# Finer-grained overlap at two points: the memory-input load with its sum of squares, and the softmax maxima and exponentials of the causal attention

A Trainium2 kernel in raw Bass, reviewed for correctness before it was run.

## The reference

~~~python
import jax, jax.numpy as jnp
from jax import lax
import numpy as np
D_MODEL = 1024
BATCH = 1
SEQ = 256
DEPTH = 2
N_A = DEPTH // 2
N_B = DEPTH - N_A
N_DENSE = (DEPTH + 1) // 2
N_MOE = DEPTH // 2
N_MEM = 256
M_HEADS = 4
M_HEAD_DIM = 64
M_W = M_HEADS * M_HEAD_DIM
A_HEADS = 4
A_QK_DIM = 96
A_V_DIM = 192
A_CHUNK = 64
A_QK_W = A_HEADS * A_QK_DIM
A_V_W = A_HEADS * A_V_DIM
A_IN = 2 * A_QK_W + 2 * A_V_W + 2 * A_HEADS + M_W
MIX_A = A_V_W + M_W
B_HEADS = 6
Q_LORA = 384
KV_LORA = 256
QK_NOPE = 128
QK_ROPE = 64
V_HEAD = 128
B_QK_HEAD = QK_NOPE + QK_ROPE
B_IN = Q_LORA + M_W
MIX_B = B_HEADS * V_HEAD + M_W
ROPE_THETA = 10000.0
Q_BLOCK = 128
D_FF = 3584
N_EXPERTS = 8
TOP_K = 2
EPS = 1e-6
kernel_name = "yoco_mlstm_mla_memory_moe_block"
def rms_norm(x, g):
    xf = x.astype(jnp.float32)
    y = xf * lax.rsqrt(jnp.mean(xf * xf, axis=-1, keepdims=True) + EPS)
    return (y * g.astype(jnp.float32)).astype(x.dtype)
def rope_angles(positions):
    inv = 1.0 / (ROPE_THETA ** (jnp.arange(0, QK_ROPE, 2, dtype=jnp.float32) / QK_ROPE))
    ang = positions.astype(jnp.float32)[..., None] * inv
    return jnp.cos(ang), jnp.sin(ang)
def apply_rope(x, cos, sin):
    x1, x2 = jnp.split(x.astype(jnp.float32), 2, axis=-1)
    return jnp.concatenate([x1 * cos - x2 * sin, x2 * cos + x1 * sin], axis=-1).astype(x.dtype)
def memory_kv(mem, norm_g, w_kv):
    B, M, _ = mem.shape
    kv = rms_norm(mem, norm_g) @ w_kv
    k, v = jnp.split(kv, 2, axis=-1)
    return k.reshape(B, M, M_HEADS, M_HEAD_DIM), v.reshape(B, M, M_HEADS, M_HEAD_DIM)
def memory_attention(q, mem_k, mem_v, q_g, k_g):
    B, S = q.shape[:2]
    q = rms_norm(q, q_g)
    k = rms_norm(mem_k, k_g)
    s = jnp.einsum('bshd,bmhd->bhsm', q, k).astype(jnp.float32) * (M_HEAD_DIM ** -0.5)
    p = jax.nn.softmax(s, axis=-1).astype(mem_v.dtype)
    return jnp.einsum('bhsm,bmhd->bshd', p, mem_v).reshape(B, S, M_W)
def mlstm_chunkwise(q, k, v, i_pre, f_pre):
    B, S, H, dk = q.shape
    dv = v.shape[-1]
    L = A_CHUNK
    NC = S // L
    f32 = jnp.float32
    def chunk(t):
        return t.astype(f32).reshape(B, NC, L, H, -1).transpose(0, 3, 1, 2, 4)
    def chunk_gate(t):
        return t.astype(f32).reshape(B, NC, L, H).transpose(0, 3, 1, 2)
    qc = chunk(q)
    kc = chunk(k) * (dk ** -0.5)
    vc = chunk(v)
    ig = chunk_gate(i_pre)
    lf = jax.nn.log_sigmoid(chunk_gate(f_pre))
    g = jnp.cumsum(lf, axis=-1)
    g_last = g[..., -1]
    w_loc = g_last[..., None] - g + ig
    m_loc = jnp.max(w_loc, axis=-1)
    e_loc = jnp.exp(w_loc - m_loc[..., None])
    C_loc = jnp.einsum('bhcld,bhcle->bhcde', vc * e_loc[..., None], kc)
    n_loc = jnp.einsum('bhcl,bhcle->bhce', e_loc, kc)
    def step(carry, xs):
        C, n, m = carry
        Cl, nl, ml, gl = xs
        m_new = jnp.maximum(gl + m, ml)
        a = jnp.exp(gl + m - m_new)
        b = jnp.exp(ml - m_new)
        C_new = a[..., None, None] * C + b[..., None, None] * Cl
        n_new = a[..., None] * n + b[..., None] * nl
        return (C_new, n_new, m_new), (C, n, m)
    init = (jnp.zeros((B, H, dv, dk), f32), jnp.zeros((B, H, dk), f32), jnp.zeros((B, H), f32))
    xs = (jnp.moveaxis(C_loc, 2, 0), jnp.moveaxis(n_loc, 2, 0),
          jnp.moveaxis(m_loc, 2, 0), jnp.moveaxis(g_last, 2, 0))
    _, (C_prev, n_prev, m_prev) = lax.scan(step, init, xs)
    C_prev = jnp.moveaxis(C_prev, 0, 2)
    n_prev = jnp.moveaxis(n_prev, 0, 2)
    m_prev = jnp.moveaxis(m_prev, 0, 2)
    a_log = g + m_prev[..., None]
    causal = jnp.tril(jnp.ones((L, L), dtype=bool))
    d_log = jnp.where(causal, g[..., :, None] - g[..., None, :] + ig[..., None, :], -jnp.inf)
    m_t = jnp.maximum(a_log, jnp.max(d_log, axis=-1))
    inter = jnp.exp(a_log - m_t)
    P = jnp.exp(d_log - m_t[..., None]) * jnp.einsum('bhctd,bhcsd->bhcts', qc, kc)
    num = inter[..., None] * jnp.einsum('bhcde,bhcte->bhctd', C_prev, qc) \
        + jnp.einsum('bhcts,bhcsd->bhctd', P, vc)
    den = inter * jnp.einsum('bhce,bhcte->bhct', n_prev, qc) + jnp.sum(P, axis=-1)
    h = num / jnp.maximum(jnp.abs(den), jnp.exp(-m_t))[..., None]
    return h.transpose(0, 2, 3, 1, 4).reshape(B, S, H, dv)
def mlstm_layer(x, norm_g, w_in, gate_bias, head_g, w_out, mem_k, mem_v, mq_g, mk_g):
    B, S, _ = x.shape
    proj = rms_norm(x, norm_g) @ w_in
    offs = [A_QK_W, 2 * A_QK_W, 2 * A_QK_W + A_V_W, 2 * A_QK_W + 2 * A_V_W,
            2 * A_QK_W + 2 * A_V_W + 2 * A_HEADS]
    q, k, v, o, ifg, mq = jnp.split(proj, offs, axis=-1)
    ifg = ifg + gate_bias
    i_pre, f_pre = ifg[..., :A_HEADS], ifg[..., A_HEADS:]
    hm = mlstm_chunkwise(q.reshape(B, S, A_HEADS, A_QK_DIM), k.reshape(B, S, A_HEADS, A_QK_DIM),
                         v.reshape(B, S, A_HEADS, A_V_DIM), i_pre, f_pre).astype(x.dtype)
    hm = rms_norm(hm, head_g.reshape(A_HEADS, A_V_DIM)).reshape(B, S, A_V_W)
    hm = hm * jax.nn.sigmoid(o)
    mo = memory_attention(mq.reshape(B, S, M_HEADS, M_HEAD_DIM), mem_k, mem_v, mq_g, mk_g)
    return x + jnp.concatenate([hm, mo], axis=-1) @ w_out
def shared_latent_kv(h, kv_norm, w_dkv, kv_a_norm, w_ukv, k_head_g, cos, sin):
    B, S, _ = h.shape
    z = rms_norm(h, kv_norm) @ w_dkv
    c_kv, k_rope = z[..., :KV_LORA], z[..., KV_LORA:]
    kv = (rms_norm(c_kv, kv_a_norm) @ w_ukv).reshape(B, S, B_HEADS, QK_NOPE + V_HEAD)
    k_nope, v = kv[..., :QK_NOPE], kv[..., QK_NOPE:]
    k = jnp.concatenate([k_nope, jnp.broadcast_to(k_rope[:, :, None, :], (B, S, B_HEADS, QK_ROPE))], axis=-1)
    k = rms_norm(k, k_head_g)
    k = jnp.concatenate([k[..., :QK_NOPE],
                         apply_rope(k[..., QK_NOPE:], cos[:, :, None], sin[:, :, None])], axis=-1)
    return k, v
def causal_block_attention(q, k, v):
    B, S, H, dq = q.shape
    scale = dq ** -0.5
    qt = q.transpose(0, 2, 1, 3)
    kt = k.transpose(0, 2, 1, 3)
    vt = v.transpose(0, 2, 1, 3)
    local_mask = jnp.tril(jnp.ones((Q_BLOCK, Q_BLOCK), dtype=bool))
    outs = []
    for blk in range(S // Q_BLOCK):
        start = blk * Q_BLOCK
        end = start + Q_BLOCK
        s = jnp.einsum('bhqd,bhkd->bhqk', qt[:, :, start:end], kt[:, :, :end]).astype(jnp.float32) * scale
        mask = jnp.concatenate([jnp.ones((Q_BLOCK, start), dtype=bool), local_mask], axis=1)
        p = jax.nn.softmax(jnp.where(mask, s, -jnp.inf), axis=-1).astype(v.dtype)
        outs.append(jnp.einsum('bhqk,bhkd->bqhd', p, vt[:, :, :end]))
    return jnp.concatenate(outs, axis=1)
def mla_layer(x, norm_g, w_in, q_a_g, w_uq, q_head_g, w_out, k_sh, v_sh, cos, sin,
              mem_k, mem_v, mq_g, mk_g):
    B, S, _ = x.shape
    proj = rms_norm(x, norm_g) @ w_in
    cq, mq = proj[..., :Q_LORA], proj[..., Q_LORA:]
    q = (rms_norm(cq, q_a_g) @ w_uq).reshape(B, S, B_HEADS, B_QK_HEAD)
    q = rms_norm(q, q_head_g)
    q = jnp.concatenate([q[..., :QK_NOPE],
                         apply_rope(q[..., QK_NOPE:], cos[:, :, None], sin[:, :, None])], axis=-1)
    att = causal_block_attention(q, k_sh, v_sh).reshape(B, S, B_HEADS * V_HEAD)
    mo = memory_attention(mq.reshape(B, S, M_HEADS, M_HEAD_DIM), mem_k, mem_v, mq_g, mk_g)
    return x + jnp.concatenate([att, mo], axis=-1) @ w_out
def swiglu(h, w_gate_up, w_down):
    g, u = jnp.split(h @ w_gate_up, 2, axis=-1)
    return (jax.nn.silu(g) * u) @ w_down
def moe_ffn(h, router, w_gate_up, w_down):
    B, S, D = h.shape
    t = h.reshape(B * S, D)
    logits = (t @ router).astype(jnp.float32)
    top_v, top_i = lax.top_k(logits, TOP_K)
    gates = jax.nn.softmax(top_v, axis=-1)
    combine = jnp.sum(jax.nn.one_hot(top_i, N_EXPERTS, dtype=jnp.float32) * gates[..., None], axis=1)
    out = jnp.zeros_like(t)
    for e in range(N_EXPERTS):
        out = out + combine[:, e:e + 1].astype(t.dtype) * swiglu(t, w_gate_up[e], w_down[e])
    return out.reshape(B, S, D)
def setup_inputs(seed: int = 0) -> dict:
    key = jax.random.key(seed)
    ks = iter(jax.random.split(key, 40))
    f32 = jnp.float32
    def w(shape, fan_in):
        return jax.random.normal(next(ks), shape, f32) * (fan_in ** -0.5)
    def gain(shape):
        return 1.0 + 0.02 * jax.random.normal(next(ks), shape, f32)
    x = jax.random.normal(next(ks), (BATCH, SEQ, D_MODEL), f32)
    mem = jax.random.normal(next(ks), (BATCH, N_MEM, D_MODEL), f32)
    offset = jax.random.randint(next(ks), (BATCH, 1), 0, 4096, dtype=jnp.int32)
    positions = jnp.arange(SEQ, dtype=jnp.int32)[None, :] + offset
    i_bias = 0.1 * jax.random.normal(next(ks), (N_A, A_HEADS), f32)
    f_bias = 3.0 + 0.1 * jax.random.normal(next(ks), (N_A, A_HEADS), f32)
    return {
        "x": x, "mem": mem, "positions": positions,
        "a_norm": gain((N_A, D_MODEL)),
        "a_w_in": w((N_A, D_MODEL, A_IN), D_MODEL),
        "a_gate_bias": jnp.concatenate([i_bias, f_bias], axis=-1),
        "a_head_norm": gain((N_A, A_V_W)),
        "a_w_out": w((N_A, MIX_A, D_MODEL), MIX_A),
        "b_norm": gain((N_B, D_MODEL)),
        "b_w_in": w((N_B, D_MODEL, B_IN), D_MODEL),
        "b_q_a_norm": gain((N_B, Q_LORA)),
        "b_w_uq": w((N_B, Q_LORA, B_HEADS * B_QK_HEAD), Q_LORA),
        "b_q_head_norm": gain((N_B, B_QK_HEAD)),
        "b_w_out": w((N_B, MIX_B, D_MODEL), MIX_B),
        "kv_norm": gain((D_MODEL,)),
        "w_dkv": w((D_MODEL, KV_LORA + QK_ROPE), D_MODEL),
        "kv_a_norm": gain((KV_LORA,)),
        "w_ukv": w((KV_LORA, B_HEADS * (QK_NOPE + V_HEAD)), KV_LORA),
        "k_head_norm": gain((B_QK_HEAD,)),
        "mem_norm": gain((DEPTH, D_MODEL)),
        "mem_w_kv": w((DEPTH, D_MODEL, 2 * M_W), D_MODEL),
        "mem_q_norm": gain((DEPTH, M_HEAD_DIM)),
        "mem_k_norm": gain((DEPTH, M_HEAD_DIM)),
        "ffn_norm": gain((DEPTH, D_MODEL)),
        "dense_w_gate_up": w((N_DENSE, D_MODEL, 2 * D_FF), D_MODEL),
        "dense_w_down": w((N_DENSE, D_FF, D_MODEL), D_FF),
        "moe_router": w((N_MOE, D_MODEL, N_EXPERTS), D_MODEL),
        "moe_w_gate_up": w((N_MOE, N_EXPERTS, D_MODEL, 2 * D_FF), D_MODEL),
        "moe_w_down": w((N_MOE, N_EXPERTS, D_FF, D_MODEL), D_FF),
    }
def reference(x, mem, positions,
              a_norm, a_w_in, a_gate_bias, a_head_norm, a_w_out,
              b_norm, b_w_in, b_q_a_norm, b_w_uq, b_q_head_norm, b_w_out,
              kv_norm, w_dkv, kv_a_norm, w_ukv, k_head_norm,
              mem_norm, mem_w_kv, mem_q_norm, mem_k_norm,
              ffn_norm, dense_w_gate_up, dense_w_down,
              moe_router, moe_w_gate_up, moe_w_down):
    cos, sin = rope_angles(positions)
    k_sh = v_sh = None
    if N_A == 0:
        k_sh, v_sh = shared_latent_kv(x, kv_norm, w_dkv, kv_a_norm, w_ukv, k_head_norm, cos, sin)
    for l in range(DEPTH):
        mem_k, mem_v = memory_kv(mem, mem_norm[l], mem_w_kv[l])
        if l < N_A:
            x = mlstm_layer(x, a_norm[l], a_w_in[l], a_gate_bias[l], a_head_norm[l], a_w_out[l],
                            mem_k, mem_v, mem_q_norm[l], mem_k_norm[l])
        else:
            j = l - N_A
            x = mla_layer(x, b_norm[j], b_w_in[j], b_q_a_norm[j], b_w_uq[j], b_q_head_norm[j], b_w_out[j],
                          k_sh, v_sh, cos, sin, mem_k, mem_v, mem_q_norm[l], mem_k_norm[l])
        hf = rms_norm(x, ffn_norm[l])
        if l % 2 == 0:
            x = x + swiglu(hf, dense_w_gate_up[l // 2], dense_w_down[l // 2])
        else:
            x = x + moe_ffn(hf, moe_router[l // 2], moe_w_gate_up[l // 2], moe_w_down[l // 2])
        if l == N_A - 1:
            k_sh, v_sh = shared_latent_kv(x, kv_norm, w_dkv, kv_a_norm, w_ukv, k_head_norm, cos, sin)
    return x
_drawn_inputs = setup_inputs
def setup_inputs(seed=0):
    import zlib
    import numpy as np
    out = dict(_drawn_inputs(seed))
    spreads = {}
    factors = {'b_norm': 4.135,
     'b_q_a_norm': 4.108,
     'b_q_head_norm': 5.347,
     'kv_norm': 8.0,
     'kv_a_norm': 4.057,
     'k_head_norm': 4.126,
     'mem_norm': 4.159,
     'mem_q_norm': 8.0,
     'mem_k_norm': 5.479}
    for name, (base, spread) in spreads.items():
        noise = np.random.default_rng([zlib.crc32(name.encode()), seed]).standard_normal(out[name].shape)
        drawn = base * np.exp(spread * noise) if base else spread * noise
        out[name] = __import__('jax').numpy.asarray(drawn.astype(out[name].dtype))
    for name, factor in factors.items():
        out[name] = (out[name] * factor).astype(out[name].dtype)
    return out
~~~

## The kernel before

This version passed the check below.

Parts that the change does not touch are left out, as marked.

~~~python
from contextlib import ExitStack
import numpy as np
import concourse.bass as bass
from concourse import mybir
ALU = mybir.AluOpType
ACT = mybir.ActivationFunctionType
AX = mybir.AxisListType
F32 = mybir.dt.float32
FR = mybir.dt.float32r
I32 = mybir.dt.int32
U32 = mybir.dt.uint32
P = 128
EPS = 1e-6
SLOTS = 6
SLOT = 2048
POOL_COLS = 384
CUTS = 3
CAP = 128
NEG = -float(2.0 ** 100)
ROPE_THETA = 10000.0
def build(nc, T, out):
    SEQ, D = T["x"].shape[1:]
    NT = SEQ // P
    KD = D // P
    NMEM = T["mem"].shape[1]
    AH = T["a_gate_bias"].shape[1] // 2
    AV = T["a_head_norm"].shape[1] // AH
    MH, MD = 4, T["mem_q_norm"].shape[1]
    MW = MH * MD
    AIN = T["a_w_in"].shape[2]
    AQ = (AIN - 2 * AH * AV - 2 * AH - MW) // (2 * AH)
    QL = T["b_q_a_norm"].shape[1]
    KVL = T["kv_a_norm"].shape[0]
    QKH = T["b_q_head_norm"].shape[1]
    BH = T["b_w_uq"].shape[2] // QKH
    ROPE = T["w_dkv"].shape[1] - KVL
    NOPE = QKH - ROPE
    VH = T["w_ukv"].shape[1] // BH - NOPE
    FF = T["dense_w_down"].shape[1]
    NE = T["moe_router"].shape[2]
    KF = FF // P
    HR = ROPE // 2
    assert NT == 2 and KD == 8 and NMEM == SEQ and MW == 256 and AH == 4 and BH == 6 and NOPE == P and VH == P
    PASSES = -(-SEQ // CAP)
# ... lines 45 to 53 left out
    HD = D // 2
# ... lines 55 to 61 left out
    FB = 2 * P
    NB = FF // FB
    PER = 3 * NB
    KH = KD // 2
    W = 2 * FB
    FFN = [("gu", 0, 0), ("gu", 0, 1)]
# ... lines 68 to 88 left out
    NS = len(stream)
# ... lines 90 to 102 left out
    BASE_FILLS = fills
    EXPERT_FILLS = 32 * PER // SLOTS
    assert place[FFN0] == 0
    with ExitStack() as ctx:
        def sb(name, shape, dt=F32):
            return ctx.enter_context(nc.sbuf_tensor(name, shape, dt))
        sems = {}
        def S(name):
            if name not in sems:
                sems[name] = ctx.enter_context(nc.semaphore(name))
            return sems[name]
        PS = ctx.enter_context(nc.psum_tensor("PS", [P, 8, 512], F32))
# ... lines 115 to 133 left out
        NG = 7 * KD + avw // P + QL // P + KVL // P + 4
# ... lines 135 to 169 left out
        VW = AV + 1
# ... lines 171 to 203 left out
        PT = carve(0, BH, 384)
# ... lines 205 to 209 left out
        g1row = arena[0:1, o:o + D]; o += D
        xe_ = slice(0, CAP)
        yhi, ylo = xhi[:, :, P:2 * P], xlo[:, :, P:2 * P]
        NC = (PASSES + 1) * NE
# ... lines 214 to 227 left out
        G = sb("G", [P, NT, P], FR)
        NORMS = ["mem", "x0", "mk0", "mk1", "mq0", "hm", "x1", "x2", "ckv", "cq", "mq1", "kh", "qh", "x3"]
# ... lines 230 to 232 left out
        nview = {
            "mem": (memS, memS, D), "x0": (xres[:, :, :], xn[:, :, :], D),
            "mk0": (nat(kS[:, 0], MD), None, MD), "mk1": (nat(kS[:, 1], MD), None, MD),
            "mq0": (nat(mqS, MD), None, MD), "hm": (nat(mix[:, :, 0:avw], AV), None, AV),
            "x1": (xres[:, :, :], xn[:, :, :], D), "x2": (xres[:, :, :], xn[:, :, :], D),
            "ckv": (zS[:, :, 0:KVL], None, KVL), "cq": (cqS, None, QL), "mq1": (nat(mqS1, MD), None, MD),
            "kh": (kF, None, QKH), "qh": (qF, None, QKH), "x3": (xres[:, :, :], xn[:, :, :], D),
        }
        LATE = ("x1", "x2", "x3")
        OWN_SUMS = ("mem", "x0", "x1", "x2", "kh", "qh", "x3")
# ... lines 243 to 276 left out
        TR = [
            ("mem", memS, 0, [(memT[:, 0], "mem0"), (memT[:, 1], "mem1")]),
            ("x0", xn, 4, [(xT, "a_norm")]),
            ("mix0", mix, 0, [(xT, "head")]),
# ... lines 281 to 287 left out
        UNITS = [(kind, t, g) for kind in ("kv", "q") for t in range(NT) for g in range(BH // 2)]
        UNITS = [(kind, t, g, u % 4) for u, (kind, t, g) in enumerate(UNITS)]
        KQT = [(full[:, 2 * g:2 * g + 2, :], n, 0) for a, b in ((kTn, kTr), (qTn, qTr))
               for full, n in ((a, P), (b, ROPE)) for g in range(BH // 2)]
        KQT = [(dst, n, u % 8) for u, (dst, n, _) in enumerate(KQT)]
        PTB = [6, 7, 0, 1, 2]
        REST = range(2, NB - 2, 2)
# ... lines 295 to 300 left out
        def hcols(b, nt):
            return slice(0, SEQ) if nt == NT else slice(b % 2 * P, b % 2 * P + P)
        def cuts_before(i):
            return 0 if i is None else PER
# ... lines 305 to 307 left out
            return FFN0 if i is None else NS
        def cut_item(b):
            return [n for n in (3 * b + 1, 3 * b + 2) if n < PER]
        def k_gain(name, g, k):
            if g is None or (g == "head" and k >= avw // P):
                return None
            return gains[:, gcol[g] + k:gcol[g] + k + 1]
        def through(name):
            return item[name] + 1
        @block.sync
        def _(sp):
            def fill_big(h, view):
                k, n = view.shape[1:]
                sp.dma_start(ring[:, h * SLOT:h * SLOT + k * n].rearrange("p (k n) -> p k n", k=k), view).then_inc(S(f"slot_full{h}"), 16)
            def fill_ffn(h, gu, dn, n):
                for view, k, ks, ns in ffn_parts(gu, dn, n):
                    dst = ring[:, h * SLOT:(h + 1) * SLOT].rearrange("p (k n) -> p k n", k=k)
                    sp.dma_start(dst[:, ks, ns], view).then_inc(S(f"slot_full{h}"), 16)
            sp.dma_start(memS, mem_d.rearrange("(t p) d -> p t d", p=P)).then_inc(S("mem_in"), 16)
            sp.dma_start(xres[:, :, :], x_d.rearrange("(t p) d -> p t d", p=P)).then_inc(S("x_in"), 16)
            for name, v in (("a_norm", T["a_norm"][0]), ("b_norm", T["b_norm"][0]), ("kv_norm", T["kv_norm"]),
                            ("mem0", T["mem_norm"].rearrange("l d -> (l d)")), ("ffn0", T["ffn_norm"].rearrange("l d -> (l d)")),
                            ("head", T["a_head_norm"][0]), ("q_a", T["b_q_a_norm"][0]), ("kv_a", T["kv_a_norm"])):
                k = v.shape[0] // P
                sp.dma_start(grow[gcol[name]:gcol[name] + k, :], v.rearrange("(k p) -> k p", p=P)).then_inc(S("gain_in"), 16)
            for name, v in (("memq0", T["mem_q_norm"]), ("memk0", T["mem_k_norm"])):
                for h in range(2):
                    sp.dma_start(grow[gcol[name]:gcol[name] + 2, h * MD:(h + 1) * MD], v).then_inc(S("gain_in"), 16)
            sp.dma_start(hrow[:, 0:QKH], T["k_head_norm"].rearrange("(a n) -> a n", a=1)).then_inc(S("gain_in"), 16)
            sp.dma_start(hrow[:, QKH:2 * QKH], T["b_q_head_norm"]).then_inc(S("gain_in"), 16)
            fill_big(place[0], stream[0][1])
            gb = T["a_gate_bias"].rearrange("a n -> n a")
            sp.dma_start(bias_i[:, :], gb[0:AH]).then_inc(S("bias_in"), 16)
            sp.dma_start(bias_f[:, :], gb[AH:2 * AH]).then_inc(S("bias_in"), 16)
            for n in (1, 2):
                fill_big(place[n], stream[n][1])
            sp.dma_start(posi[:, :], T["positions"][0].rearrange("(t p) -> p t", p=P),
                         allow_slow_non_contiguous=True).then_inc(S("pos_in"), 16)
            sp.dma_start(router[:, :, :], rows(T["moe_router"][0])).then_inc(S("router_in"), 16)
            for n, (name, view) in enumerate(stream):
                if n < 3:
                    continue
                for m in before_it[n]:
                    if stream[m][1] is None:
                        sp.wait_ge(S("lows"), m - FFN0 + 1)
                        sp.wait_ge(S("pool_lows"), m - FFN0 + 1)
                    else:
                        sp.wait_ge(S("through"), m + 1)
                if view is None:
                    fill_ffn(place[n], T["dense_w_gate_up"][0], T["dense_w_down"][0], n - FFN0)
                else:
                    fill_big(place[n], view)
            def load_experts(p, first=0):
                with sp.Fori(first, NE) as e:
                    gu = T["moe_w_gate_up"][0][bass.ds(e, 1), :, :].rearrange("e d n -> (e d) n")
                    dn = T["moe_w_down"][0][bass.ds(e, 1), :, :].rearrange("e d n -> (e d) n")
                    i = e if p is None else p * NE + e
                    for n in range(PER):
                        sp.wait_ge(S("lows"), i * PER + (PER + n - SLOTS + 1))
                        sp.wait_ge(S("pool_lows"), i * PER + (PER + n - SLOTS + 1))
                        fill_ffn((E0 + n) % SLOTS, gu, dn, n)
            for n in range(PER):
                if n < SLOTS:
                    sp.wait_ge(S("through"), occupant[(E0 + n) % SLOTS] + 1)
                else:
                    sp.wait_ge(S("lows"), PER + n - SLOTS + 1)
                    sp.wait_ge(S("pool_lows"), PER + n - SLOTS + 1)
                fill_ffn((E0 + n) % SLOTS, T["moe_w_gate_up"][0][0], T["moe_w_down"][0][0], n)
                if n == SLOTS - 1:
                    sp.dma_start(g1row, T["ffn_norm"][1:2]).then_inc(S("g1_in"), 16)
            load_experts(None, 1)
            sp.wait_ge(S("routed"), 1)
            passes = sp.value_load(cnt_i[0:1, 0:1], min_val=1, max_val=PASSES)
            with sp.If(passes > 1):
                with sp.Fori(1, passes) as p:
                    load_experts(p)
            for t in range(NT):
                sp.wait_ge(S("x_final"), t + 1)
                sp.dma_start(out[0].rearrange("(t p) d -> p t d", p=P)[:, t], xres[:, t]).then_inc(S("stored"), 16)
            sp.wait_ge(S("stored"), 16 * NT)
        @block.gpsimd
        def _(pool):
# ... lines 390 to 397 left out
            def rstd_of(name):
# ... lines 399 to 404 left out
                pool.tensor_tensor(rstd[:, e % 2, 0:g], meansq[:, e % 2, 0:g], nhalf[:, 0:g], ALU.pow).then_inc(S("rstds"), 1)
            rstd_of("mem")
            rstd_of("x0")
            pool.memset(mask_kq[:, :], 0.0).then_inc(c, 1)
# ... lines 409 to 424 left out
            for j in range(HR):
                last = pool.memset(invf[:, j:j + 1], float(inv[j]))
            last.then_inc(S("freqs"), 1)
            rstd_of("hm")
# ... lines 429 to 460 left out
            swiglu(0)
            with pool.Fori(1, passes * NE) as i:
                swiglu(i)
        @block.scalar
        def _(act):
            def square(name):
                e, (v, dst, w) = nidx[name], nview[name]
                if e > 1:
                    act.wait_ge(S("rstds"), e - 1)
                if name not in OWN_SUMS:
                    if squares_no[name] > 1:
                        act.wait_ge(S("sums"), e)
                    nc.scalar.activation(sq_of(name), v, ACT.Square, scale=float(w) ** -0.5).then_inc(S("squares"), 1)
                    return
                n = groups(name) * w
                junk = {"mem": arena[:, 2048:2048 + n], "kh": whi[:, 0:2, :].rearrange("p a b -> p (a b)")[:, 0:n],
                        "qh": wlo[:, 0:2, :].rearrange("p a b -> p (a b)")[:, 0:n]}.get(name, xflat)
                for g in range(groups(name)):
                    if name in LATE:
                        act.wait_ge(S("x_sum"), NT * LATE.index(name) + g + 1)
                    last = nc.scalar.activation(junk[:, g * w:(g + 1) * w], v[:, g], ACT.Square, scale=float(w) ** -0.5, accum_out=sums(name)[:, g:g + 1])
                last.then_inc(S("sums"), 1)
            def y_high():
                nc.scalar.activation(yhi, PS[:, 4:6, :].rearrange("p a (k n) -> p (a k) n", n=P), ACT.Copy,
                                     scale=gate[:, 0:1]).then_inc(S("y_high"), 1)
            def x_high(i):
                act.wait_ge(S("gathered"), i + 1)
                nc.scalar.activation(xhi[:, :, xe_], PS[:, 6:8, :].rearrange("p a (k n) -> p (a k) n", n=CAP),
                                     ACT.Copy).then_inc(S("xhi_ready"), 1)
            def hi_of(i, n, r=None):
                const = items_before(i) + n - CUTS + 1
                if n >= CUTS or not early(i):
                    act.wait_ge(S("through"), count(i, PER, r, 3, const))
                h = ((E0 if i is not None else 0) + n) % SLOTS
                base = filled_at[FFN0 + n] if i is None else BASE_FILLS[h] + 32 * (n // SLOTS + 1)
                act.wait_ge(S(f"slot_full{h}"), count(i, EXPERT_FILLS, r, 16, base))
                nc.scalar.activation(whi[:, n % CUTS, :], ring[:, h * SLOT:(h + 1) * SLOT], ACT.Copy).then_inc(S("highs"), 1)
# ... lines 498 to 532 left out
                            last = nc.scalar.activation(dst[:, k, :], PS[:, bank + b, (k % 2) * SEQ:(k % 2 + 1) * SEQ], ACT.Copy,
                                                        scale=1.0 if s is None else s)
                    last.then_inc(S("evicted_even"), 1)
            def mem_softmax(l, bank):
                for t in range(NT):
                    for h in range(MH):
                        if t == 0 and h == 0:
                            act.wait_ge(S("mem_max"), l + 1)
                        c = t * MH + h
                        last = nc.scalar.activation(mP[:, t, h], PS[:, bank + 2 * t + h % 2, (h // 2) * 256:(h // 2 + 1) * 256],
                                                    ACT.Exp, bias=sbias[:, c:c + 1], scale=float(MD) ** -0.5,
                                                    accum_out=ssum[:, c:c + 1])
                last.then_inc(S("mem_exp"), 1)
            def mem_turned(l, tb):
                for b in range(2):
                    act.wait_ge(S("mem_pt"), 4 * l + 2 * b + 1)
                    nc.scalar.activation(mPT[:, b, 0:2].rearrange("p h m q -> p (h m q)"), PS[:, tb + 2 * b, :],
                                         ACT.Copy).then_inc(S("mem_pt_even"), 1)
            act.wait_ge(S("mem_in"), 16)
            square("mem")
            act.wait_ge(S("x_in"), 16)
            square("x0")
            act.wait_ge(S("gains"), 2)
            evict("mem")
            evict("x0")
            for l in range(2):
                act.wait_ge(S("through"), through(f"memkv{l}"))
                act.wait_ge(S("transposed"), 4)
                nc.scalar.activation(kS[:, l], PS[:, 2 * l:2 * l + 2, 0:MW], ACT.Copy).then_inc(S("kS"), 1)
                nc.scalar.activation(memv[:, l], PS[:, 2 * l:2 * l + 2, MW:2 * MW], ACT.Copy).then_inc(S("memv"), 1)
            act.wait_ge(S("kS"), 2)
            square("mk0")
            square("mk1")
            act.wait_ge(S("through"), through("gmq"))
            act.wait_ge(S("bias_in"), 32)
            nc.scalar.activation(gi, PS[0:AH, 4, 0:SEQ], ACT.Identity, bias=bias_i[:, :]).then_inc(S("gate_in"), 1)
            nc.scalar.activation(gf, PS[0:AH, 4, SEQ:2 * SEQ], ACT.Identity, bias=bias_f[:, :]).then_inc(S("gate_in"), 1)
# ... lines 570 to 579 left out
            last.then_inc(S("qT"), 1)
            for half in range(2):
                act.wait_ge(S("through"), through(f"o{half}"))
                for t in range(NT):
                    last = nc.scalar.activation(og[:, t, half * hv:(half + 1) * hv], PS[:, (6, 0)[half] + t, 0:hv], ACT.Sigmoid)
                last.then_inc(S("og"), 1)
            act.wait_ge(S("gate_m"), 1)
# ... lines 587 to 624 left out
            for u, (kind, t, g, bank) in enumerate(UNITS):
# ... lines 626 to 634 left out
                else:
                    dst = qF.rearrange("p (t h) n -> p t h n", t=NT)[:, t, 2 * g:2 * g + 2]
                    nc.scalar.activation(dst, PS[:, bank, 0:2 * QKH].rearrange("p (h n) -> p h n", h=2), ACT.Copy)
                    if u == 6:
                        act.wait_ge(S("rstds"), nidx["qh"] - 1)
                    for h in range(2):
                        c = t * BH + 2 * g + h
                        last = nc.scalar.activation(wlo[:, 0:2, :].rearrange("p a b -> p (a b)")[:, c * QKH:(c + 1) * QKH],
                                                    PS[:, bank, h * QKH:(h + 1) * QKH], ACT.Square, scale=float(QKH) ** -0.5,
                                                    accum_out=sums("qh")[:, c:c + 1])
                last.then_inc(S("sums" if u == 11 else "unit_out"), 1)
                if u == 2:
                    mem_softmax(1, 4)
                if u == 5:
                    mem_turned(1, 4)
                    act.wait_ge(S("unit_out"), 6)
                    act.wait_ge(S("k_rope_in"), 1)
                    square("kh")
            for u, (dst, rws, bank) in enumerate(KQT):
                if u % 2 == 0:
                    act.wait_ge(S("kq_t"), u + 1)
                    nc.scalar.activation(dst, PS[0:rws, bank, :].rearrange("p (h s) -> p h s", h=2), ACT.Copy).then_inc(S("kq_even"), 1)
            act.wait_ge(S("att_max"), 1)
            for h in range(BH):
                for t, (c0, c1) in enumerate(((0, P), (P, 3 * P))):
                    last = nc.scalar.activation(Pb[:, h, c0:c1], PS[:, h, c0:c1], ACT.Exp, bias=sbias[:, t * BH + h:t * BH + h + 1],
                                                scale=float(QKH) ** -0.5, accum_out=ssum[:, t * BH + h:t * BH + h + 1])
                last.then_inc(S("att_exp"), 1)
            for u, bank in enumerate(PTB):
                if u % 2 == 0:
                    act.wait_ge(S("att_pt"), u + 1)
                    n = min(512, BH * 384 - 512 * u)
                    nc.scalar.activation(PT.rearrange("p a b -> p (a b)")[:, 512 * u:512 * u + n], PS[:, bank, 0:n],
                                         ACT.Copy).then_inc(S("att_pt_even"), 1)
            evict("mix1")
            for n in range(CUTS - 1):
                hi_of(0, n)
            square("x3")
            evict("x3")
            hi_of(0, CUTS - 1)
            act.wait_ge(S("top2"), 1)
            nc.scalar.activation(gt2[:, 2:4], gt2[:, 0:2], ACT.Exp).then_inc(S("gate2_exp"), 1)
            act.wait_ge(S("routed"), 1)
# ... lines 678 to 685 left out
        def _(pe):
# ... lines 687 to 755 left out
            pe.wait_ge(S("ident"), 1)
            pe.wait_ge(S("scaled"), nidx["mem"] + 1)
            transposes("mem")
            pe.wait_ge(S("gain_in"), 16 * 14)
            tr(PS[:, 7, 0:NG], grow)
            mm(PS[:, 6, 0:2 * QKH], lhsT=ones[0:1, :], rhs=hrow, start=True, stop=True).then_inc(S("gains_t"), 1)
            pe.wait_ge(S("scaled"), nidx["x0"] + 1)
            pe.wait_ge(S("gains"), 2)
            transposes("x0")
            evicted("mem")
            for l in range(2):
                w = slot(f"memkv{l}", KD, 2 * MW)
                natural([(2 * l, 0), (2 * l + 1, 0)], memT[:, l], w, 2 * MW).then_inc(S("through"), 1)
            evicted("x0")
            w = slot("gmq", KD, 2 * AH + MW)
            for half in range(2):
                for k in range(KD):
                    mm(PS[0:AH, 4, half * SEQ:(half + 1) * SEQ], lhsT=w[:, k, half * AH:(half + 1) * AH], rhs=xT[:, k, :],
                       start=(k == 0), stop=(k == KD - 1))
            natural([(5, 0), (5, MW)], xT, w, MW, c0=2 * AH).then_inc(S("through"), 1)
# ... lines 776 to 851 left out
            def gate_up(i, b, nt, r=None):
                for h in range(2):
                    j = cut_weights(i, gu_item(b) + h, r)
                    for k in range(KH):
                        if i is None and b == 0 and k % 2 == 0:
                            pe.wait_ge(S("x1_low"), max((h * KH + k) // 2 + 1, NT))
                        for t in range(nt):
                            x_ = slice(t * P, (t + 1) * P)
# ... lines 860 to 929 left out
            for u, (kind, t, g, bank) in enumerate(UNITS):
                if u == 0:
                    w = slot("ukv", 2, BH * (NOPE + VH))
                if u == 6:
                    w = slot("uq", 3, BH * QKH)
                if u >= 4:
                    pe.wait_ge(S("unit_out"), u - 4 + 1)
                if u == 6:
                    mem_turn(1, 4)
                if u == 8:
                    mem_attention_out(1, 4)
                src, nk, n = (ckvT, 2, 2 * (NOPE + VH)) if kind == "kv" else (cqT, 3, 2 * QKH)
                for k in range(nk):
                    last = mm(PS[:, bank, 0:n], lhsT=src[:, k, t * P:(t + 1) * P], rhs=w[:, k, g * n:(g + 1) * n],
                              start=(k == 0), stop=(k == nk - 1))
                last.then_inc(S("through") if u % 6 == 5 else S("unit"), 1)
            for u, (dst, rws, bank) in enumerate(KQT):
# ... lines 947 to 955 left out
                for h in (2 * (part % 3), 2 * (part % 3) + 1):
                    for t in range(NT):
                        v = src[:, t, h, 0:NOPE] if part < 3 else src[:, t, h, NOPE:QKH]
                        last = tr(PS[0:rws, bank, (h % 2) * SEQ + t * P:(h % 2) * SEQ + (t + 1) * P], v)
                last.then_inc(S("kq_t"), 1)
            pe.wait_ge(S("kq_even"), 6)
            pe.wait_ge(S("kq_odd"), 6)
            for h in range(BH):
                for t, (c0, c1) in enumerate(((0, P), (P, 3 * P))):
# ... lines 965 to 967 left out
                    last = mm(PS[:, h, c0:c1], lhsT=qTr[:, h, t * P:(t + 1) * P], rhs=kTr[:, h, 0:nk], start=False, stop=True)
                last.then_inc(S("att_scores"), 1)
            for u, bank in enumerate(PTB):
                for f in range(4 * u, min(4 * u + 4, 3 * BH)):
# ... lines 972 to 982 left out
                        last = mm(PS[:, 3 + c // 4, (c % 4) * VH:(c % 4 + 1) * VH], lhsT=PT[:, h, (t + m) * P:(t + m + 1) * P],
                                  rhs=vF[:, m, h, :], start=(m == 0), stop=(m == t))
            last.then_inc(S("att_out"), 1)
            pe.wait_ge(S("mixed"), 2)
            pe.wait_ge(S("att_mixed"), 1)
            transposes("mix1")
            evicted("mix1")
            project_out(1, ("bout0", "bout1"))
            transposes("x3")
            evicted("x3")
            pe.wait_ge(S("router_in"), 16)
            natural([(2, 0), (2, NE)], xT, router, NE).then_inc(S("logits"), 1)
            pe.wait_ge(S("chosen"), 1)
            mm(PS[:, 3, 0:NE], lhsT=before[:, :], rhs=chosen[:, 0], start=True, stop=True)
            mm(PS[:, 3, NE:2 * NE], lhsT=ones[:, :], rhs=chosen[:, 0], start=True, stop=False)
            mm(PS[:, 3, NE:2 * NE], lhsT=before[:, :], rhs=chosen[:, 1], start=False, stop=True)
            mm(PS[:, 3, 2 * NE:3 * NE], lhsT=ones[:, :], rhs=chosen[:, 0], start=True, stop=False)
            mm(PS[:, 3, 2 * NE:3 * NE], lhsT=ones[:, :], rhs=chosen[:, 1], start=False, stop=True).then_inc(S("ranks"), 1)
            def gather(last_sem="gathered"):
                for k in range(KD):
                    for t in range(NT):
                        last = mm(PS[:, 6 + k // 4, (k % 4) * CAP:(k % 4 + 1) * CAP], lhsT=xn[:, t, k * P:(k + 1) * P],
                                  rhs=Sx[:, t, :], start=(t == 0), stop=(t == NT - 1))
                last.then_inc(S("gathered"), 1)
            def combine(i):
                pe.wait_ge(S("y_low"), i + 1)
                pe.wait_ge(S("G_ready"), i + 1)
                for t in range(NT):
                    for hh in range(2):
                        for part in (yhi, ylo):
                            last = mm(PS[:, (6, 1)[t] + hh, :].rearrange("p (k n) -> p k n", n=P), lhsT=G[:, t, :],
                                      rhs=part[:, hh * KH:(hh + 1) * KH, :], start=part is yhi, stop=part is ylo)
                    last.then_inc(S("combined"), 1)
            pe.wait_ge(S("g1_in"), 16)
            for hh in range(2):
                last = mm(PS[:, 6 + hh, :], lhsT=ones[0:1, :], rhs=g1row[:, hh * HD:(hh + 1) * HD], start=True, stop=True)
            last.then_inc(S("g1_rows"), 1)
# ... lines 1020 to 1025 left out
            pe.wait_ge(S("x3_gained"), 1)
            gather()
            def expert(i):
                def next_tokens():
                    pe.wait_ge(S("dispatch"), i + 2)
                    pe.wait_ge(S("added"), i * NT + NT)
                    gather()
                def turn_gates():
                    pe.wait_ge(S("added"), i * NT + NT)
# ... lines 1035 to 1047 left out
        def _(dve):
# ... lines 1049 to 1054 left out
            def norm(name, gain=None):
                e, (src, dst, w), g = nidx[name], nview[name], groups(name)
                dst = src if dst is None else dst
                if name not in OWN_SUMS:
                    dve.wait_ge(S("squares"), squares_no[name])
                    v.tensor_reduce(shaped(sums(name), name), sq_of(name), AX.X, ALU.add).then_inc(S("sums"), 1)
                dve.wait_ge(S("rstds"), e + 1)
                if name in LATE:
# ... lines 1063 to 1092 left out
            def block(i, b, nt, r=None):
# ... lines 1094 to 1110 left out
                if b == NB - 1 and i is not None:
                    gathered(i + 1)
                dve.wait_ge(S("h_high"), count(i, NB, r, 1, blocks_before(i) + b + 1))
                src = PS[:, 3, :].rearrange("p (a s) -> p a s", a=2)
# ... lines 1115 to 1141 left out
            def mem_max(l, bank):
# ... lines 1143 to 1146 left out
                then(last)
                v.tensor_scalar(sbias[:, 0:8], smax[:, 0:8], -float(MD) ** -0.5, None, ALU.mult).then_inc(S("mem_max"), 1)
            def mem_turned(l, tb):
                for b in range(2):
# ... lines 1151 to 1169 left out
            v.tensor_copy(gains[:, :], PS[:, 7, 0:NG]).then_inc(S("gains"), 1)
            v.tensor_copy(hg[:, :], PS[:, 6, 0:2 * QKH]).then_inc(S("gains"), 1)
            dve.wait_ge(S("gains"), 2)
            evict("mem")
# ... lines 1174 to 1177 left out
            dve.wait_ge(S("gate_in"), 2)
            v.scalar_tensor_tensor(out=gt, in0=gf, scalar=-1.0, in1=gf, op0=ALU.mult, op1=ALU.max).then_inc(S("gate_abs"), 1)
            v.memset(gone, 1.0)
            then(v.tensor_scalar(gf, gf, 0.0, None, ALU.min))
# ... lines 1182 to 1195 left out
            for half in range(2):
                dve.wait_ge(S("through"), through(f"v{half}"))
                for t in range(NT):
                    last = v.tensor_copy(v1[:, t, 2 * half:2 * half + 2, 0:AV],
                                         PS[:, 2 + 2 * half + t, 0:hv].rearrange("p (h n) -> p h n", h=2))
                last.then_inc(S("v_out"), 1)
            for l in range(2):
# ... lines 1203 to 1221 left out
            then(v.tensor_copy(dv, src[:, :, :, AV]))
            then(v.scalar_tensor_tensor(out=dv, in0=dv, scalar=-1.0, in1=dv, op0=ALU.mult, op1=ALU.max))
            then(v.tensor_tensor(dv, dv, gN[:, 1], ALU.max))
            then(v.reciprocal(den[:, :], den[:, :]))
            hview = nat(mix[:, :, 0:avw], AV)
# ... lines 1227 to 1248 left out
            TWO_PI = 2.0 * np.pi
            part, left = [], TWO_PI
            for n in range(3):
                step = 2.0 ** (np.floor(np.log2(left)) - 7)
                part.append(float(np.floor(left / step) * step))
                left -= part[-1]
            part.append(float(np.float32(left)))
            HALF_TURN = 3.1415925
            dve.wait_ge(S("pos_in"), 16)
# ... lines 1258 to 1261 left out
            then(last)
            then(v.tensor_scalar(roti[:, :, :], rot[:, 0], float(1.0 / TWO_PI), None, ALU.mult))
            then(v.tensor_copy(rot[:, 1], roti[:, :, :]))
            for c in part:
                then(v.scalar_tensor_tensor(out=rot[:, 0], in0=rot[:, 1], scalar=-c, in1=rot[:, 0], op0=ALU.mult, op1=ALU.add))
            v.tensor_scalar(rot[:, 2], rot[:, 0], HALF_TURN, -HALF_TURN, ALU.min, ALU.max)
            then(v.tensor_scalar(rot[:, 3], rot[:, 0], float(np.pi / 2), None, ALU.add))
            then(v.tensor_scalar(rot[:, 1], rot[:, 3], float(np.pi), -TWO_PI, ALU.is_gt, ALU.mult))
            then(v.tensor_tensor(rot[:, 3], rot[:, 3], rot[:, 1], ALU.add))
            v.tensor_scalar(rot[:, 3], rot[:, 3], HALF_TURN, -HALF_TURN, ALU.min, ALU.max).then_inc(S("angles"), 1)
            swiglu(None, NT)
            add_out(FFN0 + PER)
# ... lines 1274 to 1281 left out
            for t in range(NT):
                last = v.tensor_copy(kF4[:, t, :, NOPE:QKH], per_head(zS[:, t, KVL:KVL + ROPE], BH))
            last.then_inc(S("k_rope_in"), 1)
            norm("ckv")
# ... lines 1286 to 1296 left out
            mem_out(1)
            dve.wait_ge(S("sincos"), 2)
            sin, cos = rot[:, 4], rot[:, 5]
            tmp = xT[:, :, :].rearrange("p a b -> p (a b)")[:, 0:4 * NT * BH * HR].rearrange(
                "p (q t h n) -> p q t h n", q=4, t=NT, h=BH)
            for name, full, g0 in (("kh", kF4, 0), ("qh", qF4, QKH)):
                norm(name, hg[:, g0:g0 + QKH])
                dve.wait_ge(S("scaled"), nidx[name] + 1)
                x1, x2 = full[:, :, :, NOPE:NOPE + HR], full[:, :, :, NOPE + HR:QKH]
                for q, (a, b) in enumerate(((x1, cos), (x2, sin), (x2, cos), (x1, sin))):
                    last = v.tensor_tensor(tmp[:, q], a, per_head(b, BH), ALU.mult)
                then(last)
                v.tensor_tensor(x1, tmp[:, 0], tmp[:, 1], ALU.subtract)
                v.tensor_tensor(x2, tmp[:, 2], tmp[:, 3], ALU.add).then_inc(S("roped"), 1)
            for u, (dst, n, bank) in enumerate(KQT):
                if u % 2 == 1:
                    dve.wait_ge(S("kq_t"), u + 1)
                    v.tensor_copy(dst, PS[0:n, bank, :].rearrange("p (h s) -> p h s", h=2)).then_inc(S("kq_odd"), 1)
            dve.wait_ge(S("att_scores"), BH)
            v.tensor_reduce(smax[:, 0:BH], PS[:, 0:BH, 0:P], AX.X, ALU.max)
            then(v.tensor_reduce(smax[:, BH:2 * BH], PS[:, 0:BH, P:3 * P], AX.X, ALU.max))
            v.tensor_scalar(sbias[:, 0:2 * BH], smax[:, 0:2 * BH], -float(QKH) ** -0.5, None, ALU.mult).then_inc(S("att_max"), 1)
            for u, bank in enumerate(PTB):
                if u % 2 == 1:
                    dve.wait_ge(S("att_pt"), u + 1)
                    v.tensor_copy(PT.rearrange("p a b -> p (a b)")[:, 512 * u:512 * u + 512], PS[:, bank, :]).then_inc(S("att_pt_odd"), 1)
            dve.wait_ge(S("att_exp"), BH)
            then(v.reciprocal(srec[:, 0:2 * BH], ssum[:, 0:2 * BH]))
            dve.wait_ge(S("att_out"), 1)
            for t in range(NT):
                blocks = PS[:, 3:6, :].rearrange("p a b -> p (a b)")[:, t * BH * VH:(t + 1) * BH * VH]
                last = v.tensor_tensor(mix[:, t, 0:BH * VH].rearrange("p (h n) -> p h n", h=BH),
                                       blocks.rearrange("p (h n) -> p h n", h=BH), bcast(srec[:, t * BH:(t + 1) * BH], VH), ALU.mult)
            last.then_inc(S("att_mixed"), 1)
            evict("mix1")
            for n in range(CUTS - 1):
                lo_of(0, n)
            add_out(through("bout1"), 1)
            evict("x3")
            norm("x3")
# ... lines 1337 to 1342 left out
            for t in range(NT):
                last = v.max(m8[:, t], lg[:, t])
            then(last)
            for t in range(NT):
# ... lines 1347 to 1372 left out
            for q in range(1, PASSES + 1):
                last = v.tensor_scalar(keys[:, :, q * NE:(q + 1) * NE], keys[:, :, 0:NE], -float(q * CAP), None, ALU.add)
            then(last)
            then(v.tensor_reduce(gt2[:, 10:11], PS[:, 3, 2 * NE:3 * NE], AX.X, ALU.max))
            then(v.tensor_scalar(gt2[:, 11:12], gt2[:, 10:11], float(CAP), 1.0, ALU.is_gt, ALU.add))
            for q in range(2, PASSES):
                then(v.scalar_tensor_tensor(out=gt2[:, 11:12], in0=gt2[:, 10:11], scalar=float(q * CAP), in1=gt2[:, 11:12],
                                            op0=ALU.is_gt, op1=ALU.add))
            v.tensor_copy(cnt_i[:, :], gt2[:, 11:12]).then_inc(S("routed"), 1)
# ... lines 1382 to 1396 left out
            passes = dve.value_load(cnt_i[0:1, 0:1], min_val=1, max_val=PASSES)
            def gathered(i):
                dve.wait_ge(S("xhi_ready"), i + 1)
                v.tensor_tensor(xlo[:, :, xe_], PS[:, 6:8, :].rearrange("p a (k n) -> p (a k) n", n=CAP),
                                xhi[:, :, xe_].bitcast(F32), ALU.subtract).then_inc(S("xlo_ready"), 1)
            def add(i, sem, t):
                dve.wait_ge(S("combined"), i * NT + (t + 1))
                xv = xres[:, t].rearrange("p (a b) -> p a b", a=2)
                v.tensor_tensor(xv, PS[:, (6, 1)[t]:(6, 1)[t] + 2, :], xv, ALU.add).then_inc(S(sem), 1)
            gathered(0)
            swiglu(0, 1)
            with dve.Fori(1, passes * NE) as i:
# ... lines 1409 to 1412 left out
_NAMES = ["x", "mem", "positions", "a_norm", "a_w_in", "a_gate_bias", "a_head_norm", "a_w_out", "b_norm", "b_w_in",
# ... lines 1414 to 1416 left out
def kernel(**inputs):
# ... lines 1418 to 1421 left out
    for name in _NAMES:
        a = np.ascontiguousarray(inputs[name])
        arrays[f"in_{name}"] = a
        views[name] = nc.dram_tensor(f"in_{name}", a.shape, mybir.dt.from_np(a.dtype), kind="ExternalInput").ap()
    shape = arrays["in_x"].shape
    out = nc.dram_tensor("out_x", shape, F32, kind="ExternalOutput").ap()
# ... lines 1428 to 1431 left out
~~~

## The change

The change starts dependent work earlier at two points. The memory input is loaded as two 128-row transfers, so ScalarE can square the first half while the second is still arriving. The causal attention's row maxima and biases are computed for heads 0–2 and then 3–5, so the exponentials of the first three heads overlap the remaining scores and reductions. An unused parameter of `gather` is also dropped.

~~~diff
--- before.py
+++ after.py
@@ -322,9 +322,10 @@
             def fill_ffn(h, gu, dn, n):
                 for view, k, ks, ns in ffn_parts(gu, dn, n):
                     dst = ring[:, h * SLOT:(h + 1) * SLOT].rearrange("p (k n) -> p k n", k=k)
                     sp.dma_start(dst[:, ks, ns], view).then_inc(S(f"slot_full{h}"), 16)
-            sp.dma_start(memS, mem_d.rearrange("(t p) d -> p t d", p=P)).then_inc(S("mem_in"), 16)
+            for t in range(NT):
+                sp.dma_start(memS[:, t], mem_d[t * P:(t + 1) * P]).then_inc(S("mem_in"), 16)
             sp.dma_start(xres[:, :, :], x_d.rearrange("(t p) d -> p t d", p=P)).then_inc(S("x_in"), 16)
             for name, v in (("a_norm", T["a_norm"][0]), ("b_norm", T["b_norm"][0]), ("kv_norm", T["kv_norm"]),
                             ("mem0", T["mem_norm"].rearrange("l d -> (l d)")), ("ffn0", T["ffn_norm"].rearrange("l d -> (l d)")),
                             ("head", T["a_head_norm"][0]), ("q_a", T["b_q_a_norm"][0]), ("kv_a", T["kv_a_norm"])):
@@ -475,8 +476,10 @@
                 n = groups(name) * w
                 junk = {"mem": arena[:, 2048:2048 + n], "kh": whi[:, 0:2, :].rearrange("p a b -> p (a b)")[:, 0:n],
                         "qh": wlo[:, 0:2, :].rearrange("p a b -> p (a b)")[:, 0:n]}.get(name, xflat)
                 for g in range(groups(name)):
+                    if name == "mem":
+                        act.wait_ge(S("mem_in"), 16 * (g + 1))
                     if name in LATE:
                         act.wait_ge(S("x_sum"), NT * LATE.index(name) + g + 1)
                     last = nc.scalar.activation(junk[:, g * w:(g + 1) * w], v[:, g], ACT.Square, scale=float(w) ** -0.5, accum_out=sums(name)[:, g:g + 1])
                 last.then_inc(S("sums"), 1)
@@ -547,9 +550,8 @@
                 for b in range(2):
                     act.wait_ge(S("mem_pt"), 4 * l + 2 * b + 1)
                     nc.scalar.activation(mPT[:, b, 0:2].rearrange("p h m q -> p (h m q)"), PS[:, tb + 2 * b, :],
                                          ACT.Copy).then_inc(S("mem_pt_even"), 1)
-            act.wait_ge(S("mem_in"), 16)
             square("mem")
             act.wait_ge(S("x_in"), 16)
             square("x0")
             act.wait_ge(S("gains"), 2)
@@ -653,10 +655,11 @@
             for u, (dst, rws, bank) in enumerate(KQT):
                 if u % 2 == 0:
                     act.wait_ge(S("kq_t"), u + 1)
                     nc.scalar.activation(dst, PS[0:rws, bank, :].rearrange("p (h s) -> p h s", h=2), ACT.Copy).then_inc(S("kq_even"), 1)
-            act.wait_ge(S("att_max"), 1)
             for h in range(BH):
+                if h % (BH // 2) == 0:
+                    act.wait_ge(S("att_max"), h // (BH // 2) + 1)
                 for t, (c0, c1) in enumerate(((0, P), (P, 3 * P))):
                     last = nc.scalar.activation(Pb[:, h, c0:c1], PS[:, h, c0:c1], ACT.Exp, bias=sbias[:, t * BH + h:t * BH + h + 1],
                                                 scale=float(QKH) ** -0.5, accum_out=ssum[:, t * BH + h:t * BH + h + 1])
                 last.then_inc(S("att_exp"), 1)
@@ -997,9 +1000,9 @@
             mm(PS[:, 3, NE:2 * NE], lhsT=ones[:, :], rhs=chosen[:, 0], start=True, stop=False)
             mm(PS[:, 3, NE:2 * NE], lhsT=before[:, :], rhs=chosen[:, 1], start=False, stop=True)
             mm(PS[:, 3, 2 * NE:3 * NE], lhsT=ones[:, :], rhs=chosen[:, 0], start=True, stop=False)
             mm(PS[:, 3, 2 * NE:3 * NE], lhsT=ones[:, :], rhs=chosen[:, 1], start=False, stop=True).then_inc(S("ranks"), 1)
-            def gather(last_sem="gathered"):
+            def gather():
                 for k in range(KD):
                     for t in range(NT):
                         last = mm(PS[:, 6 + k // 4, (k % 4) * CAP:(k % 4 + 1) * CAP], lhsT=xn[:, t, k * P:(k + 1) * P],
                                   rhs=Sx[:, t, :], start=(t == 0), stop=(t == NT - 1))
@@ -1311,12 +1314,16 @@
             for u, (dst, n, bank) in enumerate(KQT):
                 if u % 2 == 1:
                     dve.wait_ge(S("kq_t"), u + 1)
                     v.tensor_copy(dst, PS[0:n, bank, :].rearrange("p (h s) -> p h s", h=2)).then_inc(S("kq_odd"), 1)
-            dve.wait_ge(S("att_scores"), BH)
-            v.tensor_reduce(smax[:, 0:BH], PS[:, 0:BH, 0:P], AX.X, ALU.max)
-            then(v.tensor_reduce(smax[:, BH:2 * BH], PS[:, 0:BH, P:3 * P], AX.X, ALU.max))
-            v.tensor_scalar(sbias[:, 0:2 * BH], smax[:, 0:2 * BH], -float(QKH) ** -0.5, None, ALU.mult).then_inc(S("att_max"), 1)
+            HB = BH // 2
+            by_tile = [x[:, 0:2 * BH].rearrange("p (t h) -> p t h", t=NT) for x in (smax, sbias)]
+            for half in range(2):
+                hs = slice(half * HB, (half + 1) * HB)
+                dve.wait_ge(S("att_scores"), (half + 1) * HB)
+                v.tensor_reduce(by_tile[0][:, 0, hs], PS[:, hs, 0:P], AX.X, ALU.max)
+                then(v.tensor_reduce(by_tile[0][:, 1, hs], PS[:, hs, P:3 * P], AX.X, ALU.max))
+                v.tensor_scalar(by_tile[1][:, :, hs], by_tile[0][:, :, hs], -float(QKH) ** -0.5, None, ALU.mult).then_inc(S("att_max"), 1)
             for u, bank in enumerate(PTB):
                 if u % 2 == 1:
                     dve.wait_ge(S("att_pt"), u + 1)
                     v.tensor_copy(PT.rearrange("p a b -> p (a b)")[:, 512 * u:512 * u + 512], PS[:, bank, :]).then_inc(S("att_pt_odd"), 1)
~~~

## The check

The check is the build for the chip, then a run in the instruction-level simulator with its race detector on. The run must end, and the outputs must be finite and agree with the reference within bounds. The ways it can end:

A. it passes
B. a data race: two accesses to the same memory (SBUF, PSUM or DRAM) that nothing orders, a PSUM bank conflict among them
C. a semaphore race: a wait that different increments can meet, or an increment or clear that is not ordered with a wait and can change what the wait sees
D. deadlock or hang: instructions wait on each other for ever, whether the build finds the cycle, the simulator stops, or the run times out
E. NaN or inf turns up in an output or on the way
F. wrong values: finite, but they differ from the reference by more than the check allows
G. a read of memory that was never written or still holds another tile's data, or an access out of bounds
H. the build refuses the kernel: no space, an operand or instruction that the hardware rules do not allow, or a check of the builder such as low-precision accumulation
I. the chip stops the program with an error

## The review, before the run

**Memory load.** SyncE issues `sp.dma_start(memS[:, t], mem_d[t * P:(t + 1) * P]).then_inc(S("mem_in"), 16)` for t = 0 and 1, with no wait between them. ScalarE then runs `act.wait_ge(S("mem_in"), 16 * (g + 1))`, so it waits for 16 before reading `memS[:, 0]` and for 32 before reading `memS[:, 1]`.

The total is right: 2 × 16 = 32, and the second wait needs every increment. The first wait does not. Both transfers are in flight on one semaphore, and 16 can be made of increments from either. For example, 10 engine completions of transfer 0 plus 6 of transfer 1 release ScalarE while six engines' rows of `memS[:, 0]` are missing.

The Trainium skill's page "DMA: Bandwidth & Descriptors" describes this case. Completion is not first-in first-out per issuing engine, and two DMAs in flight should not share a semaphore when an intermediate count is awaited. Issue order on SyncE is therefore no defence.

No other line orders transfer 0 before the Square for g = 0. "mem" is event 0, so the `if e > 1` wait on `rstds` is skipped.

The visible older code avoids this pattern:
- `gain_in` is awaited at 16 * 14, which is all of 8 + 4 + 2 transfers.
- `bias_in` is awaited at 32, its total.
- `stored` is awaited at 16 * NT, its total.
- Ring slots have one semaphore each, and the visible refills wait for the old contents to be consumed.

Before the change, `mem_in` had one transfer and one wait. The new wait at 16 is the first visible partial count over concurrent DMAs, and it deserves the least trust.

Later readers of `memS` look safe. The visible `norm` path waits on `rstds`, which follows `sums`, and `sums` follows ScalarE's wait for 32.

**Shapes of the load.** `memS[:, t]` and `mem_d[t * P:(t + 1) * P]` are both 128 × 1024, and row t·128 + p lands where the old rearrangement put it.

**Attention maxima, PSUM.** VectorE waits for `att_scores` ≥ 3 and reads banks 0–2 while TensorE may write banks 3–5. After `att_max` = 1, ScalarE reads banks 0–2 while VectorE reads 3–5. No bank is shared. TensorE reuses banks 0–2 through `PTB` only for u ≥ 2. Those steps consume heads 2 and up, so they should follow exponentials that themselves followed VectorE's first read. Banks 6 and 7 were drained before the scores (`kq_even` and `kq_odd` at 6).

**`smax` and `sbias`.** The view `p (t h)` puts (t, h) in column t·6 + h, the same column ScalarE reads. The first half writes columns 0–2 and 6–8, the second 3–5 and 9–11. ScalarE's reads for heads 0–2 are disjoint from the second half's writes.

The pattern of one bare reduce, one reduce under `then`, then the scale is unchanged from the passing version.

**`att_max` counts.** There are two increments, both from VectorE in order. ScalarE waits for 1 at h = 0 and 2 at h = 3. TensorE issues all six `att_scores` increments without needing an exponential, so there is no cycle.

**`Pb`.** Its first half is now written while scores for heads 3–5 may still read `qTn`, `qTr`, `kTn` and `kTr`. The placement of `Pb` is not shown. Aliasing one of those would be a data race, but the dead natural-layout `kF` or `qF` is a more natural place. `PT` is still written only after all six exponentials in ScalarE's order, or after both halves on VectorE.

**Numerics and build.** Values are the same per head, and the operands are ordinary strided views. The parameter removed from `gather` is unused in its body, and the visible calls pass nothing.

The remaining doubt is whether the detector treats DMAs from one issuing engine as ordered. If it does, the version passes.

A 17%, B 8%, C 68%, D 1%, E 1%, F 1%, G 2%, H 1%, I 1%

Forecast: C

## The result

The version failed with a semaphore race.

~~~text
SemaphoreRace: Activation (I-1973) waits for semaphore $100 mem_in >= 16, which can be met by SP (I-52) (incremented it to 16) and also by SP (I-53) (incremented it to 32): on hardware the wait may pass after either.
~~~

## The repair

A later version passed the same check. Against the failing version:

~~~diff
--- before.py
+++ after.py
@@ -318,19 +318,19 @@
         def _(sp):
             def fill_big(h, view):
                 k, n = view.shape[1:]
                 sp.dma_start(ring[:, h * SLOT:h * SLOT + k * n].rearrange("p (k n) -> p k n", k=k), view).then_inc(S(f"slot_full{h}"), 16)
             def fill_ffn(h, gu, dn, n):
                 for view, k, ks, ns in ffn_parts(gu, dn, n):
                     dst = ring[:, h * SLOT:(h + 1) * SLOT].rearrange("p (k n) -> p k n", k=k)
                     sp.dma_start(dst[:, ks, ns], view).then_inc(S(f"slot_full{h}"), 16)
             for t in range(NT):
-                sp.dma_start(memS[:, t], mem_d[t * P:(t + 1) * P]).then_inc(S("mem_in"), 16)
+                sp.dma_start(memS[:, t], mem_d[t * P:(t + 1) * P]).then_inc(S(f"mem_in{t}"), 16)
             sp.dma_start(xres[:, :, :], x_d.rearrange("(t p) d -> p t d", p=P)).then_inc(S("x_in"), 16)
             for name, v in (("a_norm", T["a_norm"][0]), ("b_norm", T["b_norm"][0]), ("kv_norm", T["kv_norm"]),
                             ("mem0", T["mem_norm"].rearrange("l d -> (l d)")), ("ffn0", T["ffn_norm"].rearrange("l d -> (l d)")),
                             ("head", T["a_head_norm"][0]), ("q_a", T["b_q_a_norm"][0]), ("kv_a", T["kv_a_norm"])):
                 k = v.shape[0] // P
                 sp.dma_start(grow[gcol[name]:gcol[name] + k, :], v.rearrange("(k p) -> k p", p=P)).then_inc(S("gain_in"), 16)
             for name, v in (("memq0", T["mem_q_norm"]), ("memk0", T["mem_k_norm"])):
                 for h in range(2):
                     sp.dma_start(grow[gcol[name]:gcol[name] + 2, h * MD:(h + 1) * MD], v).then_inc(S("gain_in"), 16)
@@ -472,19 +472,19 @@
                     if squares_no[name] > 1:
                         act.wait_ge(S("sums"), e)
                     nc.scalar.activation(sq_of(name), v, ACT.Square, scale=float(w) ** -0.5).then_inc(S("squares"), 1)
                     return
                 n = groups(name) * w
                 junk = {"mem": arena[:, 2048:2048 + n], "kh": whi[:, 0:2, :].rearrange("p a b -> p (a b)")[:, 0:n],
                         "qh": wlo[:, 0:2, :].rearrange("p a b -> p (a b)")[:, 0:n]}.get(name, xflat)
                 for g in range(groups(name)):
                     if name == "mem":
-                        act.wait_ge(S("mem_in"), 16 * (g + 1))
+                        act.wait_ge(S(f"mem_in{g}"), 16)
                     if name in LATE:
                         act.wait_ge(S("x_sum"), NT * LATE.index(name) + g + 1)
                     last = nc.scalar.activation(junk[:, g * w:(g + 1) * w], v[:, g], ACT.Square, scale=float(w) ** -0.5, accum_out=sums(name)[:, g:g + 1])
                 last.then_inc(S("sums"), 1)
             def y_high():
                 nc.scalar.activation(yhi, PS[:, 4:6, :].rearrange("p a (k n) -> p (a k) n", n=P), ACT.Copy,
                                      scale=gate[:, 0:1]).then_inc(S("y_high"), 1)
             def x_high(i):
                 act.wait_ge(S("gathered"), i + 1)
~~~

## Which parts matter

Each of these was run through the same check:

- only the part of the repair at lines 327 to 327 (from `sp.dma_start(memS[:, t], mem_d[t * P:(t + 1) * P]).then_inc(S("mem_in"`) of the failing version: deadlocked ("DeadlockException: Deadlock detected! / simulate(): machine quiescent with 63 timeline(s) still parked — deadlock: /   core 0 I-1672: parked on SemWait { wait: SyncWait { sync_type: semaphore, id: 122, ant_name: Some("sums"), wait_mode: sem_ge_imm, wait_value: Some(1), wait_reg: None }, receive_overhead_ns: 35 }")
- only the part of the repair at lines 481 to 481 (from `act.wait_ge(S("mem_in"), 16 * (g + 1))`) of the failing version: deadlocked ("DeadlockException: Deadlock detected! / simulate(): machine quiescent with 63 timeline(s) still parked — deadlock: /   core 0 I-1672: parked on SemWait { wait: SyncWait { sync_type: semaphore, id: 121, ant_name: Some("sums"), wait_mode: sem_ge_imm, wait_value: Some(1), wait_reg: None }, receive_overhead_ns: 35 }")

## Why

**The fault.** SyncE issues two transfers back to back in `for t in range(NT):`, and both carry `.then_inc(S("mem_in"), 16)`. NT is 2, so the final value is 32. No wait stands between the two transfers, so both can be in flight together.

ScalarE waits inside `square("mem")` with `act.wait_ge(S("mem_in"), 16 * (g + 1))`. For g = 0 this is a wait for 16, placed before the Square that reads `v[:, 0]`, the first half of `memS`. The code means "transfer 0 has landed", but the semaphore only says that 16 increments have arrived.

The tool's message names this wait: `mem_in >= 16` can be met by SP I-52, which brought the count to 16, and also by SP I-53, which brought it to 32. Those are the only two increments of `mem_in`, so I-52 and I-53 are the transfers of trips t = 0 and t = 1. The second wait, for 32, needs every increment and is not in the message.

Before the change there was one transfer and one wait for 16, so the wait had a single possible source.

**The repair.** The increment becomes `S(f"mem_in{t}")` and the wait becomes `act.wait_ge(S(f"mem_in{g}"), 16)`. Each semaphore now has one transfer and is awaited at that transfer's full count. A wait for 16 on `mem_in0` can be met only by transfer 0, so this cures the ordering and does not merely quiet the checker. The half-by-half overlap stays.

**The two lines are needed together.** Each run of one part deadlocked because the names no longer matched:

- With only the increment changed, SyncE raises `mem_in0` and `mem_in1`, and ScalarE waits on `mem_in`, which nothing increments.
- With only the wait changed, SyncE raises `mem_in`, and ScalarE waits on `mem_in0`, which nothing increments.

In ScalarE's program the wait comes first, then the Squares, then `last.then_inc(S("sums"), 1)` after the loop. ScalarE stops at the wait, so `sums` never reaches 1. The printed entry, parked on `sums` with value 1, is therefore a consequence. That waiter is probably GpSimd's `rstd_of("mem")`, whose body is left out. These deadlocks come from splitting the repair and are not the original fault.

**Unrelated lines.** The halved attention maxima, the two `att_max` waits and the parameter dropped from `gather` are the same in the repaired version, which passed.

**Not settled.** The failing run reported the race and no output, so no run shows a wrong value. Going back to a single wait for 32 before the first Square should also remove the race, at the cost of the overlap; not run.

## On a chip

It could do harm on a chip: the Trainium skill's page "DMA: Bandwidth & Descriptors" says each of up to 16 DMA engines adds its own increment, and reports that two transfers in flight on one semaphore let a partial wait pass on trn2 while some partitions were still stale. Here ScalarE could sum the squares of rows of `memS[:, 0]` that have not landed, giving those rows a wrong norm. This rests on that page and the code; no chip run is shown.

## The review in hindsight

The review found the fault and chose the right letter. The deciding step was to ask what each wait proves, not only whether the total adds up: 32 needs every increment, but "16 can be made of increments from either". It then checked that no other line ordered transfer 0 before the first Square, including that the `rstds` wait is skipped because "mem" is event 0.

The comparison with the older waits in the same kernel also helped. `gain_in`, `bias_in` and `stored` are all awaited at their totals, which singled out the new partial count.

It named one remaining doubt, whether the detector treats transfers from one issuing engine as ordered. The message settles that: both SP transfers are named as able to meet the wait. The review also found no fault in the attention half of the change, though the placement of `Pb` was not shown and it could not rule out an alias there; the repaired version passed with that half unchanged.

## What to carry to other kernels

When one transfer is split into several so that work can start earlier, check every wait below the semaphore's final total. If two transfers can be in flight on one semaphore, a partial count does not say which of them has landed, even when one engine issued both in order. Give each in-flight piece its own semaphore and wait for that piece's full count, or wait only for the total. Rename the increment and the wait together, since changing either one alone deadlocked here.
